# A change to a kernel

A Trainium2 kernel in raw Bass. Each change is traced through the code before it is run; then its result is given, and at the end why.

## The inputs

From the reference program:

~~~python
D_MODEL = 1024
BATCH = 1
SEQ = 256
DEPTH = 2
HEAD_DIM = 64
POOL_WINDOWS = (2, 4, 8, 16)
POOL_GROUPS = 4
POOL_GROUP_DIM = 64
POOL_WIDTH = POOL_GROUPS * POOL_GROUP_DIM
DIFF_HEADS = 4
DIFF_V_DIM = 2 * HEAD_DIM
DIFF_QK_WIDTH = DIFF_HEADS * 2 * HEAD_DIM
DIFF_WIDTH = DIFF_HEADS * DIFF_V_DIM
SB_HEADS = 4
SB_WIDTH = SB_HEADS * HEAD_DIM
FOX_HEADS = 4
FOX_WIDTH = FOX_HEADS * HEAD_DIM
N_BRANCHES = 4
BRANCH_WIDTHS = (POOL_WIDTH, DIFF_WIDTH, SB_WIDTH, FOX_WIDTH)
MIX_WIDTH = POOL_WIDTH + DIFF_WIDTH + SB_WIDTH + FOX_WIDTH
IN_SPLITS = (POOL_WIDTH,
             DIFF_QK_WIDTH, DIFF_QK_WIDTH, DIFF_WIDTH,
             SB_WIDTH, SB_WIDTH, SB_WIDTH,
             FOX_WIDTH, FOX_WIDTH, FOX_WIDTH, FOX_HEADS,
             N_BRANCHES * D_MODEL)
D_IN = sum(IN_SPLITS)
D_FF = -(-(8 * D_MODEL) // (3 * 256)) * 256
Q_BLOCK = 128
ROPE_THETA = 10000.0
NORM_EPS = 1e-6
kernel_name = 'hybrid_gated_parallel_mixers'
_drawn_inputs = setup_inputs
def setup_inputs(seed: int = 0) -> dict:
    key = jax.random.key(seed)
    ks = jax.random.split(key, 22)
    branch_row_scale = jnp.concatenate(
        [jnp.full((w,), w ** -0.5, jnp.float32) for w in BRANCH_WIDTHS])[:, None]
    return {
        'x': _normal(ks[0], (BATCH, SEQ, D_MODEL), 1.0),
        'attn_norm': 1.0 + _normal(ks[1], (DEPTH, D_MODEL), 0.02),
        'ffn_norm': 1.0 + _normal(ks[2], (DEPTH, D_MODEL), 0.02),
        'w_in': _normal(ks[3], (DEPTH, D_MODEL, D_IN), D_MODEL ** -0.5),
        'b_gate': _normal(ks[4], (DEPTH, N_BRANCHES, D_MODEL), 0.1),
        'b_forget': 3.0 + _normal(ks[5], (DEPTH, FOX_HEADS), 0.5),
        'pool_w': _normal(ks[6], (DEPTH, POOL_GROUPS, POOL_GROUP_DIM, POOL_GROUP_DIM), POOL_GROUP_DIM ** -0.5),
        'pool_scale': 1.0 + _normal(ks[7], (DEPTH, POOL_WIDTH), 0.02),
        'diff_q_norm': 1.0 + _normal(ks[8], (DEPTH, HEAD_DIM), 0.02),
        'diff_k_norm': 1.0 + _normal(ks[9], (DEPTH, HEAD_DIM), 0.02),
        'diff_subln': 1.0 + _normal(ks[10], (DEPTH, DIFF_V_DIM), 0.02),
        'lam_q1': _normal(ks[11], (DEPTH, HEAD_DIM), 0.1),
        'lam_k1': _normal(ks[12], (DEPTH, HEAD_DIM), 0.1),
        'lam_q2': _normal(ks[13], (DEPTH, HEAD_DIM), 0.1),
        'lam_k2': _normal(ks[14], (DEPTH, HEAD_DIM), 0.1),
        'fox_q_norm': 1.0 + _normal(ks[15], (DEPTH, HEAD_DIM), 0.02),
        'fox_k_norm': 1.0 + _normal(ks[16], (DEPTH, HEAD_DIM), 0.02),
        'w_branch': _normal(ks[17], (DEPTH, MIX_WIDTH, D_MODEL), 1.0) * branch_row_scale,
        'w_out': _normal(ks[18], (DEPTH, D_MODEL, D_MODEL), D_MODEL ** -0.5),
        'w_ffn_up': _normal(ks[19], (DEPTH, D_MODEL, 2 * D_FF), D_MODEL ** -0.5),
        'w_ffn_down': _normal(ks[20], (DEPTH, D_FF, D_MODEL), D_FF ** -0.5),
    }
def setup_inputs(seed=0):
    import zlib
    import numpy as np
    out = dict(_drawn_inputs(seed))
    spreads = {}
    factors = {'ffn_norm': 3.148,
     'pool_scale': 4.962,
     'diff_q_norm': 5.343,
     'diff_k_norm': 5.142,
     'diff_subln': 5.259,
     'lam_q1': 2.732,
     'lam_q2': 2.81,
     'lam_k2': 2.675,
     'fox_q_norm': 8.0,
     'fox_k_norm': 8.0}
    for name, (base, spread) in spreads.items():
        noise = np.random.default_rng([zlib.crc32(name.encode()), seed]).standard_normal(out[name].shape)
        drawn = base * np.exp(spread * noise) if base else spread * noise
        out[name] = __import__('jax').numpy.asarray(drawn.astype(out[name].dtype))
    for name, factor in factors.items():
        out[name] = (out[name] * factor).astype(out[name].dtype)
    return out
~~~

## The kernel

This version passes the check below. Parts that the changes do not touch are left out, as marked.

~~~python
import math
from contextlib import ExitStack
import numpy as np
import concourse.bass as bass
from concourse import mybir
F32 = mybir.dt.float32
F32R = mybir.dt.float32r
BF16 = mybir.dt.bfloat16
I32 = mybir.dt.int32
ALU = mybir.AluOpType
ACT = mybir.ActivationFunctionType
AX_X = mybir.AxisListType.X
P = 128
TT = 2
SEQ = TT * P
DEPTH = 2
D = 1024
KD = D // P
HD = 64
# ... lines 20 to 23 left out
OFF = dict(u=0, dq=256, dk=768, dv=1280, sq=1792, sv=2304, fk=2816, f=3328, gate=3332)
REACH = 144
LINE = 2048
# ... lines 27 to 29 left out
ITEMS = [
    ("dq", "w_in", [(OFF["dq"], 512)], KD),
# ... lines 32 to 34 left out
    ("fkfv", "w_in", [(OFF["fk"], 512)], KD),
# ... lines 36 to 38 left out
ITEMS += [(("gate", g), "w_in", [(OFF["gate"] + g * NC, NC)], KD) for g in range(8)]
# ... lines 40 to 75 left out
GROUPS = {FIRST["dq"]: 4, LAST[("out", 1)] - 3: 4, FIRST[("ffg", 0)]: 4, U - 4: 4}
# ... lines 77 to 80 left out
MASKS_AT = 12
AHEAD = 4
assert (OFF["gate"] + 8 * NC, U) == (7428, 144)
G0 = FIRST[("gate", 0)]
B0 = FIRST[("branch", 0, 0)]
O0 = FIRST[("out", 0)]
F0 = FIRST[("ffg", 0)]
JOBS = [("diff", h) for h in range(4)] + [("fox", p) for p in range(2)]
def timetable(*entries):
    table = {}
    for slot, stage, *args in entries:
        table.setdefault(slot, []).append((stage, *args))
    return table
MIXING_PE = [
# ... lines 95 to 102 stand in the diff
BIAS_AT = [G0 + 1 + 4 * g for g in range(8)]
PE_MID = {0: [("tr_norm", "attn", 1, 0), ("tr_norm", "attn", 1, 1)],
          F0 - 4: [("tr_norm", "ffn", 0, 0)],
          F0: [("tr_norm", "ffn", 1, 0), ("tr_norm", "ffn", 1, 1)]}
PE_NEXT = ("tr_norm", "attn", 0, 0)
QK_BANKS = {"dq": "TO", "dk": "AB"}
def stage_parts(stage, *args):
    if stage == "tr_norm":
        which, t, b = args
        return [((stage, which, t, b), "ABTO"[2 * t + b])]
    if stage == "tr_qk":
        return [((stage, args[0], t), QK_BANKS[args[0]][t]) for t in range(TT)]
    if stage == "tr_ss":
        return [((stage, t), "TO"[t]) for t in range(TT)]
    if stage in ("cum", "pool_a", "pool_b", "tr_forget"):
        return [((stage,), "T")]
    if stage in ("sb_scores", "sb_sums"):
        return [((stage, args[0]), "AB")]
    if stage == "sb_out":
        return [((stage, args[0]), "O")]
    if stage == "scores":
# ... lines 124 to 130 stand in the diff
STAGE_EVENTS = [e for e, _ in stage_parts(*PE_NEXT)]
for _u in range(U):
    for _s in PE_TIMETABLE.get(_u, []) + PE_MID.get(_u, []):
        STAGE_EVENTS += [e for e, _ in stage_parts(*_s)]
QUAD = 32
NQUAD = P // QUAD
FF_BLOCKS = [4] * NPAIR + [2]
FF_DONE = [FIRST[("ffu", _p)] + 4 for _p in range(NPAIR)] + [LAST["fflast"] + 1]
# ... lines 139 to 148 stand in the diff
for _s, _at in PROBS_AT.items():
    for _u, _way in zip(_at, ("probs_out", "probs_back")):
        SPREAD_AT.setdefault(_u, []).append((_s, _way))
for _p, _u in enumerate(FF_TURN):
    for _a in range(NQUAD):
        SPREAD_AT.setdefault(_u + AHEAD + _a, []).append((("act", _p), _a))
EARLY = [name for g, size in GROUPS.items() for name, last in LAST.items() if g <= last < g + size]
MIXING_ACT = [
    (4, "qk_norm", "dq"), (8, "ss"), (10, "ss_evac"), (11, "lambda_sums"), (14, "qk_norm", "dk"), (14, "sb_logs", 0),
    (14, "sb_split", 0), (16, "sb_weights", 0), (19, "svfq"), (20, "sb_logs", 1), (21, "sb_split", 1), (21, "sb_evac", 0),
# ... lines 159 to 168 stand in the diff
    (14, "qk_norm", "dk"), (14, "sb_mask", 0), (14, "sb_split", 0), (16, "turn", "dq"), (19, "sb_mask", 1),
    (20, "sb_split", 1), (22, "sb_evac", 0), (23, "qk_evac", "dq"), (24, "qk_evac", "dk"), (25, "sb_evac", 1),
    (25, "maxima", "diff", 0), (27, "softmax", "diff", 0), (27, "probs_turn", "diff", 0), (29, "pf"), (29, "fox_norm"),
    (29, "fox_forget"), (30, "maxima", "diff", 1), (32, "softmax", "diff", 1), (32, "probs_turn", "diff", 1), (32, "gate", 0),
# ... lines 173 to 183 stand in the diff
             (1, "norm_evac", "attn", 1, 0), (1, "norm_evac", "attn", 1, 1), (1, "squares", "attn", 1)]
    ffn = [(F0 - 3, "residual", "out", 0, 0), (F0 - 3, "gain", "ffn", 0, 0),
           (F0 - 3, "residual", "out", 0, 1), (F0 - 3, "gain", "ffn", 0, 1),
           (F0 - 1, "residual", "out", 1, 0), (F0 - 1, "gain", "ffn", 1, 0),
           (F0 - 1, "norm_evac", "ffn", 0, 0),
           (F0, "residual", "out", 1, 1), (F0, "gain", "ffn", 1, 1), (F0, "norm_evac", "ffn", 0, 1), (F0, "squares", "ffn", 0),
           (F0 + 1, "norm_evac", "ffn", 1, 0), (F0 + 1, "norm_evac", "ffn", 1, 1), (F0 + 1, "squares", "ffn", 1), (F0 + 2, "norm_ffn")]
    for p in range(NPAIR):
        ffn += [(FIRST[("ffu", p)], "ff_gate", p)]
    ffn += [(FF_DONE[NPAIR], "ff_gate", NPAIR)]
    for p, u in enumerate(FF_DONE):
        ffn += [(u, "ff_up", p), (FF_TURN[p], "act_turn", p), (FF_TURN[p] + 6, "act_evac", p)]
    ffn += [(U - 3, "residual", "down", 0, 0), (U - 3, "gain", "attn", 0, 0),
            (U - 3, "residual", "down", 0, 1), (U - 3, "gain", "attn", 0, 1),
# ... lines 198 to 202 left out
DVE_ORDER = evacuations(MIXING_DVE, *BRANCHES)
ACT_TIMETABLE, DVE_TIMETABLE = timetable(*ACT_ORDER), timetable(*DVE_ORDER)
def evac_events(order):
    out = []
    for _, *s in order:
        if s[0] == "norm_evac":
            out += [("norm", *s[1:])]
        elif s[0] == "pool_evac_b":
# ... lines 211 to 213 left out
        elif s[0] == "pv_evac" and s[1] == "fox":
            out += [("fox", s[2])]
        elif s[0] == "diff_evac":
            out += [("diff", s[1])]
        elif s[0] == "merged_evac":
# ... lines 219 to 250 left out
def build(nc, x, attn_norm, ffn_norm, w_in, b_gate, w_branch, w_out, w_ffn_up, w_ffn_down, consts, params, turned_x, out):
# ... lines 252 to 258 left out
    with ExitStack() as ctx:
# ... lines 260 to 270 left out
        def nth(semaphore, layer, event):
            order_in_layer = event_order[id(semaphore)]
            if layer == 0 and event in first_norm:
                return first_norm[event]
            return layer * len(order_in_layer) + order_in_layer[event] + more_in_first[id(semaphore)]
# ... lines 276 to 282 left out
        wide = sb("wide", [P, TT, 4 * D])
# ... lines 284 to 307 left out
        oT = [sb("oT_hi", [P, 10, SEQ], F32R, mixing, LINE), sb("oT_lo", [P, 10, SEQ], F32R, mixing, LINE)]
        queries = [sb(f"queries_{part}", [P, 4, SEQ], F32R, mixing, LINE) for part in ("hi", "lo")]
        keys = [sb(f"keys_{part}", [P, 4, SEQ], F32R, mixing) for part in ("hi", "lo")]
        qT = {"dq": queries, "dk": keys, "fq": queries, "fk": keys}
# ... lines 312 to 317 left out
        foxes = {"fq": fox_gained[:, :, 0:256], "fk": fox_gained[:, :, 256:512]}
# ... lines 319 to 322 left out
        forget_window = {(w, t): forget_rows[:, 8 * i + 4 * t:8 * i + 4 * t + P] for i, w in enumerate(("fq", "fk")) for t in range(TT)}
        forgets = {w: forget_rows[:, 8 * i:8 * i + P].rearrange("p (h r) -> p h r", h=4)[:, :, 0:8]
                   .rearrange("p h (t f) -> p t h f", t=TT) for i, w in enumerate(("fq", "fk"))}
        forgetsT = {"fq": queries[0][:, 2, :], "fk": keys[0][:, 2, :]}
# ... lines 327 to 331 left out
        probs_of = {"diff": [probs_diff[:, :]], "fox": [sb1[:, 0, :], sb1[:, 1, :]]}
# ... lines 333 to 340 left out
        def xn(which, t):
            at, width = {"dq": (2048, 512), "dk": (0, 512), "fq": (512, 256), "fk": (768, 256), "fox": (512, 512)}[which]
# ... lines 343 to 360 left out
        def turning(stage):
            kind = stage if isinstance(stage, str) else stage[0]
            blocks = FF_BLOCKS[stage[1]] if kind == "act" else 4
            return (*{"act": normed_place, "dq": unused, "diff": late, "merged": late}.get(kind, early), blocks)
        probs_turning = {**{("diff", h): wide[:, 0, 3072 + 384 * (h % 2):3456 + 384 * (h % 2)] for h in range(4)},
                         **{("fox", p): wide[:, 0, 3072:3840] for p in range(2)}}
        probs_spread = {**{("diff", h): wide[:, h % 2, 2048:2432] for h in range(4)},
                        ("fox", 0): wide[:, 1, 3072:3840], ("fox", 1): probs_room[:, 384:1152]}
        def probs_blocks(job):
            return probs_spread[job].rearrange("p (g i k q) -> p i k g q", g=NQUAD, i=1 if job[0] == "diff" else 2, k=3)
# ... lines 371 to 385 left out
        bank = {"A": bankAB[:, 0, :], "B": bankAB[:, 1, :], "T": bankT[:, :], "O": bankO[:, :]}
# ... lines 387 to 394 left out
        stage_done = signal("stage_done", STAGE_EVENTS, -2 * TT)
        lhs_hi = signal("lhs_hi", evac_events(ACT_ORDER), KD - 2 - 2 * TT)
        lhs_lo = signal("lhs_lo", evac_events(DVE_ORDER), KD - 2 * TT)
# ... lines 398 to 405 left out
        bias_loaded = [sem("bias_loaded0"), sem("bias_loaded1")]
# ... lines 407 to 410 left out
        squares = signal("squares", [(w, t) for w in ("dq", "dk", "fq", "fk") for t in range(TT)])
        normed = signal("normed", [(w, t) for w in ("dq", "dk", "fox") for t in range(TT)])
        rotated = signal("rotated", [(w, t) for w in ("dq", "dk", "fq", "fk") for t in range(TT)])
# ... lines 414 to 419 left out
        turned = [(w, t) for w in ("dq", "dk") for t in range(TT)] + ["fq", "fk"]
# ... lines 421 to 437 left out
        o_d_ready = signal("o_d_ready", range(4))
# ... lines 439 to 442 left out
        gate_ready = signal("gate_ready", [(g, t) for g in range(8) for t in range(TT)])
# ... lines 444 to 465 left out
        dram_probs = {(kind, h): nc.dram_tensor(f"probs_{kind}{h}", (NQUAD, QUAD, NQUAD, (1 if kind == "diff" else 2) * 96), F32, kind="Internal").ap()
# ... lines 467 to 491 left out
        def probs_from_dram(engine, layer, job):
            if job in (("diff", 2), ("diff", 3)):
                engine.wait_ge(probsT_ready, nth(probsT_ready, layer, job[1] - 2))
            if job == ("fox", 1):
                engine.wait_ge(stage_done, nth(stage_done, layer, ("pv", "diff", 3)))
# ... lines 497 to 505 left out
        def released_by(name, t):
            return {
                "dq": (normed, ("dq", t)), "pf": (u_ready, t), "dk": (normed, ("dk", t)), "ss": (ss_staged, t),
                "svfq": (squares, ("fq", t)), "fkfv": (squares, ("fk", t)), "dv": (v_ready, ("dv", t)),
                "gate": (gate_ready, (name[1], t)), "branch": (gated, (*name[1:], t)),
# ... lines 511 to 515 left out
        def _(sp):
# ... lines 517 to 531 left out
            def load_turned_x(e):
                part = slice(KD + e * 2 * SEQ, KD + (e + 1) * 2 * SEQ)
# ... lines 534 to 539 left out
            tiles = w_in[0, 2 * P:4 * P, OFF["dq"]:OFF["dq"] + NC].rearrange("(k p) n -> k p n", p=P)
# ... lines 541 to 600 left out
            for t, j in ((0, 0), (0, 1), (1, 0)):
                half = slice(j * NC, (j + 1) * NC)
# ... lines 603 to 608 left out
        def _(pool):
# ... lines 610 to 617 left out
            pool.memset(forgets["fk"][:, :, :, 0:2], 1.0).then_inc(fills_ready, 1)
# ... lines 619 to 622 left out
            for layer in range(DEPTH):
# ... lines 624 to 633 left out
                def rotate(which, t):
                    i = ("dq", "dk").index(which)
# ... lines 636 to 647 left out
                def fox_gain(which, t):
                    i = 2 + ("fq", "fk").index(which)
# ... lines 650 to 653 left out
                for which in ("dq", "dk"):
                    for t in range(TT):
                        rotate(which, t)
                for which in ("fq", "fk"):
# ... lines 658 to 676 left out
        def _(act):
# ... lines 678 to 690 left out
            def lhs_part(layer, event, dst, src, scale=None):
                ins = act.activation(dst, src, ACT.Copy) if scale is None else act.activation(dst, src, ACT.Copy, scale=scale)
                ins.then_inc(lhs_hi, 1)
# ... lines 694 to 703 left out
            def norm_evac(layer, which, t, b):
                act.wait_ge(stage_done, nth(stage_done, layer, ("tr_norm", which, t, b)))
                lhs_part(layer, ("norm", which, t, b), hT[0][:, 4 * b:4 * b + 4, t * P:(t + 1) * P],
# ... lines 707 to 711 left out
            def fox_staged(layer, which, item, c0, values):
                at = 256 * ("fq", "fk").index(which)
# ... lines 714 to 720 left out
            def qk_norm(layer, which):
                if which == "dk":
                    act.wait_ge(stage_done, nth(stage_done, layer, ("tr_ss", 1)))
# ... lines 724 to 735 left out
            def qk_evac(layer, which):
                if which in TURN_AT:
                    wait_spread(act, layer, which)
                for t in range(TT):
                    if which in TURN_AT:
                        src = spread_columns(which, t, (0, 4))
                    else:
                        act.wait_ge(stage_done, nth(stage_done, layer, ("tr_qk", which, t)))
                        src = bank[QK_BANKS[which][t]].rearrange("p (h g q) -> p h g q", h=4, g=NQUAD)
                    act.activation(by_quads(qT[which][0], (0, 4), t), src, ACT.Copy).then_inc(qkT_hi, 1)
            def pool_evac_a(layer):
                act.wait_ge(stage_done, nth(stage_done, layer, ("pool_a",)))
                act.activation(pooledT, bank["T"].rearrange("p (n q) -> p n q", n=2), ACT.Copy).then_inc(pooled, 1)
            def pool_evac_b(layer):
                act.wait_ge(stage_done, nth(stage_done, layer, ("pool_b",)))
                for pr in range(2):
                    lhs_part(layer, ("pool", pr), oT[0][:, pr, :], bank["T"][:, pr * SEQ:(pr + 1) * SEQ], psc[:, pr:pr + 1])
# ... lines 753 to 758 left out
            def ss_evac(layer):
                for t in range(TT):
                    act.wait_ge(stage_done, nth(stage_done, layer, ("tr_ss", t)))
# ... lines 762 to 774 left out
            def sb_logs(layer, pair):
                act.wait_ge(stage_done, nth(stage_done, layer, ("sb_scores", pair)))
# ... lines 777 to 784 left out
            def sb_weights(layer, pair):
                act.wait_ge(stage_done, nth(stage_done, layer, ("sb_sums", pair)))
                act.activation(sb1[:, :, :], bankAB[:, :, 0:384], ACT.Exp).then_inc(sb_w, 1)
            def sb_evac(layer, pair):
                act.wait_ge(stage_done, nth(stage_done, layer, ("sb_out", pair)))
                lhs_part(layer, ("sb", pair), oT[0][:, 6 + pair, :], bank["O"][:, 0:SEQ])
# ... lines 791 to 793 left out
            def fkfv(layer):
                fox_staged(layer, "fk", "fkfv", 0, v_f)
            def fox_evac(layer, which):
                wait_spread(act, layer, "fox")
                at = 2 * ("fq", "fk").index(which)
# ... lines 799 to 801 left out
            def forget_evac(layer):
                act.wait_ge(stage_done, nth(stage_done, layer, ("tr_forget",)))
                act.activation(forgetsT["fq"], bank["T"][:, 0:SEQ], ACT.Copy)
                act.activation(forgetsT["fk"], bank["T"][:, SEQ:2 * SEQ], ACT.Copy).then_inc(forgetsT_ready, 1)
            def softmax(layer, kind, h):
                act.wait_ge(maxed, nth(maxed, layer, (kind, h)))
                if (kind, h) != jobs[0]:
                    act.wait_ge(probs_ready, nth(probs_ready, layer, jobs[jobs.index((kind, h)) - 1]))
                for b, m in (("A", 0), ("B", 1)):
                    act.activation(expd[:, m, P:P + SEQ], bank[b][:, P:P + SEQ], ACT.Exp, bias=nmx[:, m:m + 1],
                                   accum_out=den[:, m:m + 1])
                    last = act.activation(expd[:, m, 0:P], bank[b][:, 0:P], ACT.Exp, bias=nmx[:, 2 + m:3 + m],
                                          accum_out=den[:, 2 + m:3 + m])
                last.then_inc(exped, 1)
            def probs_evac(layer, kind, h):
                wait_probs(act, layer, (kind, h))
                if layer or h >= 2:
                    act.wait_ge(stage_done, nth(stage_done, layer, ("pv", "diff", h - 2)) if h >= 2 else
                                nth(stage_done, layer - 1, ("pv", "fox", 1)))
                act.activation(probsT[:, h % 2, :].rearrange("p (k g q) -> p k g q", k=3, g=NQUAD), probs_blocks((kind, h))[:, 0, :, :, :],
                               ACT.Copy).then_inc(probsT_ready, 1)
# ... lines 823 to 829 stand in the diff
            def sigmoid(layer, n, t):
                act.wait_ge(gate_ready, nth(gate_ready, layer, (2 * n + 1, t)))
                g = wide[:, t, n * D:(n + 1) * D]
                act.activation(g, g, ACT.Sigmoid).then_inc(gate_open, 1)
            def merged_evac(layer, j):
                for t in range(TT):
                    act.wait_ge(stage_done, nth(stage_done, layer, ("tr_merged", j, t)))
                    lhs_part(layer, ("merged", j, t), hT[0][:, 4 * j:4 * j + 4, t * P:(t + 1) * P],
                             bank[("AB", "TO")[j][t]].rearrange("p (k q) -> p k q", k=4))
            def ff_gate(layer, p):
                item, width = (("ffg", p), NC) if p < NPAIR else ("fflast", 256)
                if p == 0:
                    act.wait_ge(y_ready["ffn"], nth(y_ready["ffn"], layer, "y"))
                for t in range(TT):
                    wait_item(act, layer, item, t)
# ... lines 845 to 848 left out
            def act_evac(layer, p):
                wait_spread(act, layer, ("act", p))
                for t in range(TT):
                    lhs_part(layer, ("act", p, t), by_quads(aT[0], act_blocks(p), t), spread_columns(("act", p), t, (0, FF_BLOCKS[p])))
            def nothing(*_):
                pass
            stages = dict(residual=nothing, gain=nothing, squares=row_squares, norm_ffn=nothing, norm_evac=norm_evac,
                          qk_norm=qk_norm, lambda_sums=lambda_sums, lambdas=nothing, pf=pf, sb_split=sb_split, maxima=nothing,
                          sb_mask=nothing, fox_norm=nothing,
                          fox_forget=fox_forget, qk_evac=qk_evac, cum_evac=nothing, pool_evac_a=pool_evac_a,
                          pool_evac_b=pool_evac_b, ss=ss, ss_evac=ss_evac, sb_logs=sb_logs, svfq=svfq,
                          sb_weights=sb_weights, sb_evac=sb_evac, forget_evac=forget_evac, fox_evac=fox_evac, fkfv=fkfv, dv=dv,
                          softmax=softmax, probs_evac=probs_evac, pv_evac=pv_evac, diff_norm=nothing,
                          diff_evac=diff_evac, gate=nothing, sigmoid=sigmoid, branch=nothing,
                          merged_evac=merged_evac, ff_gate=ff_gate, ff_up=nothing, turn=nothing, probs_turn=nothing, act_turn=nothing, act_evac=act_evac)
# ... lines 864 to 866 left out
            act.dma_start(raw[:, 0, 0, :], w_in[0, 0:P, OFF["dq"]:OFF["dq"] + NC]).then_inc(first_tile_loaded[0], 16)
            act.dma_start(raw[:, 0, 1, :], w_in[0, P:2 * P, OFF["dq"]:OFF["dq"] + NC]).then_inc(raw_loaded[0], 16)
# ... lines 869 to 882 left out
            for g in range(DEPTH * U):
                layer, u = divmod(g, U)
                for stage, *args in ACT_TIMETABLE.get(u, ()):
                    if g < 2 and stage in ("norm_evac", "gain", "squares") or (stage, *args) == NORM_AHEAD:
                        continue
                    stages[stage](layer, *args)
# ... lines 889 to 900 left out
        def _(vec):
# ... lines 902 to 911 left out
            def lhs_rest(layer, event, dst, src, high, scale=None):
                vec.wait_ge(lhs_hi, nth(lhs_hi, layer, event))
                if scale is None:
                    ins = vec.tensor_tensor(dst, src, high.bitcast(F32), ALU.subtract)
                else:
                    ins = vec.scalar_tensor_tensor(out=dst, in0=src, scalar=scale, in1=high.bitcast(F32),
                                                   op0=ALU.mult, op1=ALU.subtract)
                ins.then_inc(lhs_lo, 1)
# ... lines 920 to 946 left out
            def gain(layer, which, t, j):
                if layer == DEPTH:
                    return
                half = slice(j * NC, (j + 1) * NC)
# ... lines 951 to 962 left out
            def norm_evac(layer, which, t, b):
                lhs_rest(layer, ("norm", which, t, b), hT[1][:, 4 * b:4 * b + 4, t * P:(t + 1) * P],
                         bank["ABTO"[2 * t + b]].rearrange("p (k q) -> p k q", k=4),
                         hT[0][:, 4 * b:4 * b + 4, t * P:(t + 1) * P])
            def head_sums(layer, which):
                for t in range(TT):
                    vec.wait_ge(squares, nth(squares, layer, ("fk" if which == "fox" else which, t)))
# ... lines 970 to 978 left out
            def head_norm(layer, which):
                heads, n = 8, TT * 8
                if which != "dq":
# ... lines 982 to 987 left out
                rsqrt(n + TT if which == "dq" else n)
# ... lines 989 to 993 left out
                if which == "dq":
# ... lines 995 to 1027 left out
            def cum_evac(layer):
                vec.wait_ge(stage_done, nth(stage_done, layer, ("cum",)))
                cumulated = bank["T"][:, 0:8].rearrange("p (t h) -> p t h", t=TT)
# ... lines 1031 to 1035 left out
                vec.tensor_scalar(forgets["fk"][:, :, :, 2:4], forgets["fq"][:, :, :, 0:2], -1.0, None, ALU.mult) \
                    .then_inc(forget_out, 1)
            def pool_evac_b(layer):
                vec.wait_ge(lhs_hi, nth(lhs_hi, layer, ("pool", 1)))
                for pr in range(2):
                    lhs_rest(layer, ("pool", pr), oT[1][:, pr, :], bank["T"][:, pr * SEQ:(pr + 1) * SEQ], oT[0][:, pr, :],
# ... lines 1042 to 1059 left out
            def fox_evac(layer, which):
                vec.wait_ge(qkT_hi, nth(qkT_hi, layer, which))
                at = 2 * ("fq", "fk").index(which)
                for t in range(TT):
                    high, low = (by_quads(part, (0, 2), t) for part in qT[which])
                    last = vec.tensor_tensor(low, spread_columns("fox", t, (at, at + 2)), high.bitcast(F32), ALU.subtract)
# ... lines 1066 to 1075 left out
            def sb_evac(layer, pair):
                lhs_rest(layer, ("sb", pair), oT[1][:, 6 + pair, :], bank["O"][:, 0:SEQ], oT[0][:, 6 + pair, :])
            def maxima(layer, kind, h):
                vec.wait_ge(stage_done, nth(stage_done, layer, ("scores", kind, h)))
# ... lines 1080 to 1084 left out
            def softmax(layer, kind, h):
# ... lines 1086 to 1092 left out
                if kind == "diff":
# ... lines 1094 to 1097 left out
                        .then_inc(vec_step, 1)
                    vec.wait_ge(vec_step, count_step())
                    vec.scalar_tensor_tensor(out=probs_diff[:, P:P + SEQ], in0=expd[:, 1, P:P + SEQ], scalar=r[:, 1:2],
                                             in1=probs_diff[:, P:P + SEQ], op0=ALU.mult, op1=ALU.add)
                    last = vec.scalar_tensor_tensor(out=probs_diff[:, 0:P], in0=expd[:, 1, 0:P], scalar=r[:, 3:4],
                                                    in1=probs_diff[:, 0:P], op0=ALU.mult, op1=ALU.add)
                else:
                    for i in range(2):
                        vec.tensor_scalar(probs_of["fox"][i][:, P:P + SEQ], expd[:, i, P:P + SEQ], r[:, i:i + 1], None, ALU.mult)
                        last = vec.tensor_scalar(probs_of["fox"][i][:, 0:P], expd[:, i, 0:P],
                                                 r[:, 2 + i:3 + i], None, ALU.mult)
                last.then_inc(probs_ready, 1)
            def pv_evac(layer, kind, h):
                if kind == "diff":
                    vec.wait_ge(stage_done, nth(stage_done, layer, ("pv", kind, h)))
# ... lines 1113 to 1119 stand in the diff
                    ins = vec.reduce_sum(m_[:, 4 * t:4 * t + 4], scratch(t, TA).rearrange("p (h d) -> p h d", h=4), AX_X)
                ins.then_inc(vec_step, 1)
                vec.wait_ge(vec_step, count_step())
                vec.tensor_scalar(m_[:, 0:8], m_[:, 0:8], 1.0 / P, EPS, ALU.mult, ALU.add).then_inc(vec_step, 1)
                vec.wait_ge(vec_step, count_step())
                rsqrt(8)
                for t in range(TT):
                    last = vec.tensor_tensor(o_d[:, t, :, :], o_d[:, t, :, :],
                                             y_[:, 4 * t:4 * t + 4].unsqueeze(2).broadcast_to([P, 4, P]), ALU.mult)
                last.then_inc(o_normed, 1)
            def diff_evac(layer, t):
                vec.wait_ge(lhs_hi, nth(lhs_hi, layer, ("diff", t)))
                src = spread_columns("diff", t, (0, 4))
                high, low = (by_quads(part, (2, 6), t) for part in oT)
                for k in range(4):
                    last = vec.scalar_tensor_tensor(out=low[:, k, :, :], in0=src[:, k, :, :], scalar=gsub,
                                                    in1=high[:, k, :, :].bitcast(F32), op0=ALU.mult, op1=ALU.subtract)
                last.then_inc(lhs_lo, 1)
            def gate(layer, g):
                if g == 1:
# ... lines 1140 to 1145 stand in the diff
                    wait_item(vec, layer, ("gate", g), t)
                    vec.wait_ge(bias_loaded[g % 2], 16 * (4 * layer + g // 2 + 1))
                    vec.scalar_tensor_tensor(out=wide[:, t, g * NC:(g + 1) * NC], in0=item_bank(layer, ITEM_AT[("gate", g)], t),
                                             scalar=y_attn[:, t:t + 1], in1=bias[:, g % 2, :], op0=ALU.mult,
                                             op1=ALU.add).then_inc(gate_ready, 1)
            def branch(layer, j, n):
                for t in range(TT):
                    wait_item(vec, layer, ("branch", j, n), t)
                    vec.wait_ge(gate_open, nth(gate_open, layer, (n, t)))
                    g = wide[:, t, n * D + j * NC:n * D + (j + 1) * NC]
                    vec.tensor_tensor(g, item_bank(layer, ITEM_AT[("branch", j, n)], t), g, ALU.mult).then_inc(gated, 1)
            def merged_evac(layer, j):
                for t in range(TT):
                    lhs_rest(layer, ("merged", j, t), hT[1][:, 4 * j:4 * j + 4, t * P:(t + 1) * P],
# ... lines 1160 to 1183 left out
            def turn(layer, stage):
                if stage == "dq":
                    turn_blocks(layer, stage, *(rotated, ("dq", 1)), lambda t: xn("dq", t))
                elif stage == "fox":
                    turn_blocks(layer, stage, *(rotated, ("fk", 1)), lambda t: fox_gained[:, t, :])
                elif stage == "diff":
                    turn_blocks(layer, stage, *(o_normed, "normed"), lambda t: o_d[:, t, :, :].rearrange("p h d -> p (h d)"))
            def probs_turn(layer, kind, h):
                vec.wait_ge(probs_ready, nth(probs_ready, layer, (kind, h)))
                if (kind, h) not in jobs[:2]:
                    vec.wait_ge(probs_out, 16 * nth(probs_out, layer, jobs[jobs.index((kind, h)) - (2 if kind == "diff" else 1)]))
# ... lines 1195 to 1203 left out
            def act_evac(layer, p):
                for t in range(TT):
                    lhs_rest(layer, ("act", p, t), by_quads(aT[1], act_blocks(p), t),
# ... lines 1207 to 1209 left out
            stages = dict(qk_sums=qk_sums, row_mean=row_mean, residual=residual, gain=gain, squares=nothing, norm_ffn=norm_ffn, norm_evac=norm_evac,
                          qk_norm=qk_norm, lambda_sums=lambda_sums, lambdas=lambdas, pf=pf_items, sb_split=sb_split, maxima=maxima,
                          fox_forget=fox_forget, qk_evac=qk_evac, cum_evac=cum_evac, pool_evac_a=nothing,
                          pool_evac_b=pool_evac_b, ss=nothing, ss_evac=ss_evac, sb_logs=nothing, svfq=nothing,
                          sb_mask=sb_mask, fox_norm=fox_norm,
                          sb_weights=nothing, sb_evac=sb_evac, forget_evac=nothing, fox_evac=fox_evac, fkfv=nothing, dv=nothing,
                          softmax=softmax, probs_evac=nothing, pv_evac=pv_evac, diff_norm=diff_norm,
                          diff_evac=diff_evac, gate=gate, sigmoid=nothing, branch=branch,
                          merged_evac=merged_evac, ff_gate=ff_gate, ff_up=ff_up, turn=turn, probs_turn=probs_turn, act_turn=act_turn, act_evac=act_evac)
            vec.memset(warm[:, :], 0.0).then_inc(warm_ready, 1)
            def first_lo(k):
# ... lines 1221 to 1224 left out
                vec.scalar_tensor_tensor(out=hT[1][:, k, :], in0=first_x[:, k, :], scalar=first_gain[:, k:k + 1],
                                         in1=hT[0][:, k, :].bitcast(F32), op0=ALU.mult, op1=ALU.subtract).then_inc(lhs_lo, 1)
# ... lines 1227 to 1235 left out
            for g in range(DEPTH * U):
# ... lines 1237 to 1245 left out
                for stage, *args in DVE_TIMETABLE.get(u, ()):
                    if g < 2 and stage in ("norm_evac", "gain") or (stage, *args) == NORM_AHEAD:
                        continue
                    ahead = stage == "gain" and args[0] == "attn" and u > F0
                    behind = stage == "residual" and args[0] == "down" and u == 0
                    stages[stage](layer + ahead - behind, *args)
# ... lines 1252 to 1264 left out
        def _(pe):
            identity = c("ident")
            last_read = {b: None for b in "ABTO"}
            def take(banks, *freed):
                for b in banks:
                    if last_read[b] is not None:
                        sig, layer, event = last_read[b]
                        pe.wait_ge(sig, nth(sig, layer, event))
                    last_read[b] = freed
# ... lines 1274 to 1277 left out
            def product_pair(halves, start, stop):
                for a_part, b_part in ((0, 0), (0, 1), (1, 0)):
                    for dst, a, b in halves:
# ... lines 1281 to 1283 left out
            def tr_norm(layer, which, t, b):
                pe.wait_ge(hn_ready[which], nth(hn_ready[which], layer, (t, b)))
                name = "ABTO"[2 * t + b]
                take(name, lhs_lo, layer, ("norm", which, t, b))
                for k in range(4):
                    ins = pe.transpose(bank[name][:, k * P:(k + 1) * P], hn(t)[:, (4 * b + k) * P:(4 * b + k + 1) * P], identity)
                ins.then_inc(stage_done, 1)
            def tr_qk(layer, which):
                for t in range(TT):
                    pe.wait_ge(rotated, nth(rotated, layer, (which, t)))
                    name = QK_BANKS[which][t]
                    take(name, qkT_ready, layer, (which, t))
                    for k in range(4):
                        ins = pe.transpose(bank[name][:, k * P:(k + 1) * P], xn(which, t)[:, k * P:(k + 1) * P], identity)
                    ins.then_inc(stage_done, 1)
            def tr_forget(layer):
                pe.wait_ge(forget_out, nth(forget_out, layer, "aug"))
                take("T", forgetsT_ready, layer, "both")
                for i, which in enumerate(("fq", "fk")):
                    for t in range(TT):
                        at = i * SEQ + t * P
                        ins = pe.transpose(bank["T"][:, at:at + P], forget_window[which, t], identity)
                ins.then_inc(stage_done, 1)
            def tr_ss(layer):
                for t in range(TT):
                    pe.wait_ge(ss_staged, nth(ss_staged, layer, t))
                    take("TO"[t], sT_ready, layer, t)
                    for k in range(4):
                        ins = pe.transpose(bank["TO"[t]][:, k * P:(k + 1) * P], scratch(t, SQ)[:, k * P:(k + 1) * P], identity)
                    ins.then_inc(stage_done, 1)
            def cum(layer):
                pe.wait_ge(forget_out, nth(forget_out, layer, "softplus"))
                take("T", forget_out, layer, "aug")
                sp = fg[:, 4, :]
                pe.matmul(bank["T"][:, 0:8], c("minus_upto"), sp, start=True, stop=False, skip_group_check=True)
                ins = pe.matmul(bank["T"][:, 4:8], c("minus_ones"), sp[:, 0:4], start=False, stop=True, skip_group_check=True)
                ins.then_inc(stage_done, 1)
            def pool_a(layer):
# ... lines 1322 to 1324 left out
                take("T", pooled, layer, "pooled")
                for g in range(4):
                    r, at = (g % 2) * HD, (g // 2) * SEQ
                    pe.matmul(bank["T"][r:r + HD, at:at + REACH], pool_u[0][:, g * HD:(g + 1) * HD], c(f"band0_{g}"),
                              start=(g < 2), stop=False, skip_group_check=True)
                    ins = pe.matmul(bank["T"][r:r + HD, at + P:at + SEQ], pool_u[1][:, g * HD:(g + 1) * HD], c(f"band1_{g}"),
                                    start=False, stop=True, skip_group_check=True)
                ins.then_inc(stage_done, 1)
            def pool_b(layer):
                pe.wait_ge(pooled, nth(pooled, layer, "pooled"))
                take("T", lhs_lo, layer, ("pool", 1))
                for pr in range(2):
                    ins = pe.matmul(bank["T"][:, pr * SEQ:(pr + 1) * SEQ], poolw[:, pr, :], pooledT[:, pr, :],
                                    start=(pr == 0), stop=True, skip_group_check=True)
                ins.then_inc(stage_done, 1)
            def sb_scores(layer, pair):
# ... lines 1341 to 1343 left out
                take("AB", sb_w, layer, pair)
                rows = [slice(i * HD, (i + 1) * HD) for i in range(2)]
# ... lines 1346 to 1353 left out
                ins.then_inc(stage_done, 1)
            def sb_sums(layer, pair):
# ... lines 1356 to 1363 left out
                ins.then_inc(stage_done, 1)
            def sb_out(layer, pair):
                pe.wait_ge(sb_w, nth(sb_w, layer, pair))
                pe.wait_ge(v_ready, nth(v_ready, layer, ("sv", 1)))
                take("O", lhs_lo, layer, ("sb", pair))
                for i in range(2):
                    r, h = i * HD, 2 * pair + i
                    pe.matmul(bank["O"][r:r + HD, 0:SEQ], v_s[:, 0, h * HD:(h + 1) * HD], sb1[:, i, 0:SEQ],
                              start=True, stop=False, skip_group_check=True)
                    ins = pe.matmul(bank["O"][r:r + HD, P:SEQ], v_s[:, 1, h * HD:(h + 1) * HD], sb1[:, i, SEQ:SEQ + P],
                                    start=False, stop=True, skip_group_check=True)
                ins.then_inc(stage_done, 1)
            def scores(layer, kind, h):
                pe.wait_ge(masks_ready, 1)
                q, k = ("dq", "dk") if kind == "diff" else ("fq", "fk")
                for event in (("dq", 1), ("dk", 1)) if kind == "diff" else ("fq", "fk"):
# ... lines 1380 to 1382 left out
                take("AB", exped, layer, (kind, h))
                rows = [slice(i * HD, (i + 1) * HD) for i in range(2)]
# ... lines 1385 to 1388 left out
                if kind == "fox":
                    four = [slice(32 * n, 32 * n + 4) for n in (2 * h, 2 * h + 1)]
                    for i, r in enumerate(four):
                        pe.matmul(bank["AB"[i]][:, P:P + SEQ], forgetsT["fq"][r, P:SEQ], forgetsT["fk"][r, :],
                                  start=False, stop=False, skip_group_check=True)
                    for i, r in enumerate(four):
                        pe.matmul(bank["AB"[i]][:, 0:P], forgetsT["fq"][r, 0:P], forgetsT["fk"][r, 0:P],
# ... lines 1396 to 1399 left out
                    ins = pe.matmul(diagonal, masks[:, 0, :], masks[:, 1:2, :].broadcast_to([P, 2, P]),
                                    start=False, stop=True, skip_group_check=True)
                ins.then_inc(stage_done, 1)
            def pv(layer, kind, h):
                if kind == "diff":
                    pe.wait_ge(probsT_ready, nth(probsT_ready, layer, h))
                    pe.wait_ge(v_ready, nth(v_ready, layer, ("dv", 1)))
                    take("O", o_d_ready, layer, h)
                    v = [v_d[:, t, h * P:(h + 1) * P] for t in range(TT)]
                    o = bank["O"]
                    pe.matmul(o[:, 0:P], probsT[:, h % 2, 0:P], v[0], start=True, stop=False, skip_group_check=True)
                    pe.matmul(o[:, P:SEQ], probsT[:, h % 2, P:SEQ], v[0], start=False, stop=False, skip_group_check=True)
                    ins = pe.matmul(o[:, P:SEQ], probsT[:, h % 2, SEQ:SEQ + P], v[1], start=False, stop=True, skip_group_check=True)
                else:
# ... lines 1414 to 1421 stand in the diff
                        ins = pe.matmul(o[:, P:SEQ], v_f[:, 1, v], blocks[:, i, 2, :, :], start=False, stop=True,
                                        skip_group_check=True)
                ins.then_inc(stage_done, 1)
            def tr_merged(layer, j):
                for t in range(TT):
                    pe.wait_ge(merged_ready, nth(merged_ready, layer, (j, t)))
                    name = ("AB", "TO")[j][t]
                    take(name, lhs_lo, layer, ("merged", j, t))
                    for k in range(4):
                        ins = pe.transpose(bank[name][:, k * P:(k + 1) * P], merged(t)[:, (4 * j + k) * P:(4 * j + k + 1) * P], identity)
                    ins.then_inc(stage_done, 1)
            stages = dict(tr_norm=tr_norm, tr_qk=tr_qk, tr_forget=tr_forget, tr_ss=tr_ss, cum=cum, pool_a=pool_a, pool_b=pool_b,
                          sb_scores=sb_scores, sb_sums=sb_sums, sb_out=sb_out, scores=scores, pv=pv,
                          tr_merged=tr_merged)
            def lhs_of(name, k, t):
                kind = name if isinstance(name, str) else name[0]
                if kind == "branch":
                    event = (("pool", k) if k < 2 else ("diff", t) if k < 6 else ("sb", k - 6) if k < 8 else ("fox", k - 8))
                    return oT, event
# ... lines 1441 to 1451 left out
            def wait_low(layer, event):
                if nth(lhs_lo, layer, event) > reached["low"]:
                    reached["low"] = nth(lhs_lo, layer, event)
                    pe.wait_ge(lhs_lo, nth(lhs_lo, layer, event))
# ... lines 1456 to 1489 left out
            def first_unit(u):
# ... lines 1491 to 1502 left out
                def low(k):
                    pe.wait_ge(lhs_lo, k + 1)
# ... lines 1505 to 1529 left out
            for layer in range(DEPTH):
                u = 0 if layer else GROUPS[0]
                while u < U:
                    if layer == 0 and u == FIRST["dk"]:
                        pe.wait_ge(consts_loaded, 16)
                    for stage, *args in PE_TIMETABLE.get(u, ()):
                        stages[stage](layer, *args)
# ... lines 1537 to 1540 left out
                    else:
# ... lines 1542 to 1545 left out
                        for stage, *args in PE_MID.get(u, ()):
                            stages[stage](layer, *args)
# ... lines 1548 to 1558 left out
            for q in range(2):
                columns = slice(q * NC // 2, (q + 1) * NC // 2)
                take("AB"[q], lhs_lo, DEPTH - 1, ("act", NPAIR, 1))
# ... lines 1562 to 1583 left out
def turned_input(inputs):
    x = np.asarray(inputs["x"], dtype=np.float32)[0]
    gain = np.asarray(inputs["attn_norm"], dtype=np.float32)[0].reshape(KD, P).T
    tiles = x.T.reshape(KD, P, SEQ).transpose(1, 0, 2).reshape(P, KD * SEQ)
    return np.ascontiguousarray(np.concatenate([gain, tiles], axis=1))
def kernel(**inputs):
# ... lines 1590 to 1592 left out
    arrays, args = {}, []
    for name in _INS:
        a = np.ascontiguousarray(inputs[name])
        arrays[f"in_{name}_dram"] = a
        args.append(nc.dram_tensor(f"in_{name}_dram", a.shape, mybir.dt.from_np(a.dtype), kind="ExternalInput").ap())
    consts = np.concatenate(list(constant_blocks().values()), axis=1)
    arrays["consts_dram"] = consts
    args.append(nc.dram_tensor("consts_dram", consts.shape, F32, kind="ExternalInput").ap())
    arrays["params_dram"] = parameter_block(inputs)
    args.append(nc.dram_tensor("params_dram", arrays["params_dram"].shape, F32, kind="ExternalInput").ap())
    arrays["turned_x_dram"] = turned_input(inputs)
    args.append(nc.dram_tensor("turned_x_dram", arrays["turned_x_dram"].shape, F32, kind="ExternalInput").ap())
    args.append(nc.dram_tensor("out_dram", (1, SEQ, D), F32, kind="ExternalOutput").ap())
    build(nc, *args)
    r = _run(nc, [arrays], core_ids=[0])
    return r.results[0]["out_dram"]
~~~

## The check

Each version is built for the chip and then run in the instruction-level simulator with its race detector on. The run must end, and the outputs must be finite and agree with the reference within bounds. A version can fail by a data race, a semaphore race, a deadlock, NaN or inf, wrong values, a read of memory that it has not written, or a refusal by the build. The simulator fills memory that was never written with NaN and refuses most reads of bytes that still belong to an earlier tile.

## Change 1, to the kernel above

~~~diff
--- before.py
+++ after.py
@@ -95,8 +95,8 @@
     (9, "tr_ss"), (14, "sb_scores", 0), (18, "sb_sums", 0), (20, "sb_out", 0), (20, "sb_scores", 1), (23, "sb_sums", 1),
     (24, "tr_qk", "dk"), (25, "sb_out", 1), (25, "scores", "diff", 0), (30, "scores", "diff", 1), (35, "cum"),
     (35, "scores", "diff", 2), (35, "pv", "diff", 0), (37, "scores", "diff", 3), (37, "tr_forget"), (42, "pv", "diff", 1),
-    (42, "scores", "fox", 0), (47, "pv", "diff", 2), (47, "scores", "fox", 1), (47, "pool_a"), (47, "pv", "diff", 3),
-    (50, "pool_b"), (50, "pv", "fox", 0), (56, "pv", "fox", 1), (68, "tr_merged", 0), (73, "tr_merged", 1)]
+    (42, "scores", "fox", 0), (42, "pv", "diff", 2), (45, "pv", "diff", 3), (45, "pool_a"), (47, "scores", "fox", 1),
+    (47, "pool_b"), (56, "pv", "fox", 0), (56, "pv", "fox", 1), (68, "tr_merged", 0), (73, "tr_merged", 1)]
 _PE = [(0, "tr_norm", "attn", 0, 1)] + MIXING_PE + [(F0, "tr_norm", "ffn", 0, 1)]
 _PE.sort(key=lambda e: e[0])
 PE_TIMETABLE = timetable(*_PE)
@@ -124,7 +124,7 @@
         kind, h = args
         return [((stage, kind, h), "AB")]
     if stage == "pv":
-        return [((stage, *args), "O")]
+        return [((stage, *args), "T" if args == ["fox", 1] else "O")]
     if stage == "tr_merged":
         return [((stage, args[0], t), ("AB", "TO")[args[0]][t]) for t in range(TT)]
     raise ValueError(stage)
@@ -139,10 +139,10 @@
 FF_TURN = [_u + 1 for _u in FF_DONE[:-1]] + [FF_DONE[-1] + 4]
 TURN_AT = {"dq": 16, "fox": 33, "diff": 48}
 SPREAD_AT = {}
-ROWS_AT = {"dq": (20, 20), "fox": (37, 38), "diff": (53, 54)}
+ROWS_AT = {"dq": (20, 20), "fox": (36, 37), "diff": (50, 51)}
 BY_DRAM = tuple(ROWS_AT)
-PROBS_AT = {("diff", 0): (31, 33), ("diff", 1): (36, 39), ("diff", 2): (40, 42), ("diff", 3): (43, 45), ("fox", 0): (45, 47),
-            ("fox", 1): (52, 52)}
+PROBS_AT = {("diff", 0): (31, 32), ("diff", 1): (35, 36), ("diff", 2): (40, 41), ("diff", 3): (42, 43), ("fox", 0): (45, 47),
+            ("fox", 1): (51, 52)}
 for _s, _at in ROWS_AT.items():
     for _u, _way in zip(_at, ("out", "back")):
         SPREAD_AT.setdefault(_u, []).append((_s, _way))
@@ -159,10 +159,10 @@
     (21, "fkfv"), (22, "sb_weights", 1), (23, "qk_evac", "dq"), (24, "qk_evac", "dk"), (25, "sb_evac", 1), (25, "dv"),
     (27, "softmax", "diff", 0), (30, "pf"), (30, "fox_forget"), (32, "softmax", "diff", 1), (34, "probs_evac", "diff", 0),
     (36, "softmax", "diff", 2), (37, "forget_evac"), (38, "softmax", "diff", 3), (39, "fox_evac", "fq"),
-    (39, "fox_evac", "fk"), (41, "probs_evac", "diff", 1), (42, "softmax", "fox", 0), (46, "probs_evac", "diff", 2),
-    (46, "probs_evac", "diff", 3), (46, "sigmoid", 0, 0), (48, "softmax", "fox", 1), (48, "pool_evac_a"),
-    (48, "sigmoid", 0, 1), (48, "sigmoid", 1, 0), (48, "sigmoid", 1, 1), (49, "pool_evac_b"), (50, "pv_evac", "fox", 0),
-    (53, "sigmoid", 2, 1), (53, "sigmoid", 2, 0), (55, "diff_evac", 1), (55, "diff_evac", 0), (56, "pv_evac", "fox", 1),
+    (39, "fox_evac", "fk"), (41, "probs_evac", "diff", 1), (42, "probs_evac", "diff", 2), (42, "softmax", "fox", 0),
+    (44, "probs_evac", "diff", 3), (46, "pool_evac_a"), (46, "sigmoid", 0, 0), (48, "softmax", "fox", 1),
+    (48, "sigmoid", 0, 1), (48, "sigmoid", 1, 0), (48, "sigmoid", 1, 1), (49, "pool_evac_b"), (53, "sigmoid", 2, 1),
+    (53, "sigmoid", 2, 0), (55, "diff_evac", 1), (55, "diff_evac", 0), (56, "pv_evac", "fox", 0), (56, "pv_evac", "fox", 1),
     (60, "sigmoid", 3, 0), (61, "sigmoid", 3, 1), (69, "merged_evac", 0), (72, "merged_evac", 1)]
 MIXING_DVE = [
     (3, "qk_sums", "dq"), (5, "row_mean"), (5, "qk_norm", "dq"), (7, "lambda_sums"), (7, "ss_evac"), (10, "lambdas"),
@@ -173,11 +173,11 @@
     (32, "cum_evac"), (33, "maxima", "diff", 2), (33, "turn", "fox"), (36, "pv_evac", "diff", 0), (36, "gate", 1),
     (37, "softmax", "diff", 2), (37, "probs_turn", "diff", 2), (37, "maxima", "diff", 3), (39, "softmax", "diff", 3),
     (39, "probs_turn", "diff", 3), (39, "fox_evac", "fq"), (39, "fox_evac", "fk"), (40, "gate", 2), (41, "pv_evac", "diff", 1),
-    (41, "maxima", "fox", 0), (41, "softmax", "fox", 0), (41, "probs_turn", "fox", 0), (44, "gate", 3),
-    (47, "pv_evac", "diff", 2), (47, "maxima", "fox", 1), (47, "pv_evac", "diff", 3), (48, "softmax", "fox", 1),
-    (48, "probs_turn", "fox", 1), (49, "diff_norm"), (49, "turn", "diff"), (49, "gate", 4), (49, "pool_evac_b"),
-    (51, "pv_evac", "fox", 0), (52, "gate", 5), (55, "diff_evac", 1), (55, "diff_evac", 0), (56, "gate", 6),
-    (57, "pv_evac", "fox", 1), (60, "gate", 7), (69, "merged_evac", 0), (71, "merged_evac", 1)]
+    (41, "maxima", "fox", 0), (41, "pv_evac", "diff", 2), (41, "softmax", "fox", 0), (41, "probs_turn", "fox", 0),
+    (44, "gate", 3), (45, "pv_evac", "diff", 3), (46, "diff_norm"), (46, "turn", "diff"), (47, "maxima", "fox", 1),
+    (48, "softmax", "fox", 1), (48, "probs_turn", "fox", 1), (49, "gate", 4), (49, "pool_evac_b"), (52, "gate", 5),
+    (55, "diff_evac", 1), (55, "diff_evac", 0), (56, "gate", 6), (57, "pv_evac", "fox", 0), (57, "pv_evac", "fox", 1),
+    (60, "gate", 7), (69, "merged_evac", 0), (71, "merged_evac", 1)]
 def evacuations(mixing, *branches):
     norms = [(0, "residual", "down", 1, 1), (0, "gain", "attn", 1, 1),
              (0, "norm_evac", "attn", 0, 0), (0, "norm_evac", "attn", 0, 1), (0, "squares", "attn", 0),
@@ -823,7 +823,7 @@
             def pv_evac(layer, kind, h):
                 if kind == "fox":
                     act.wait_ge(stage_done, nth(stage_done, layer, ("pv", kind, h)))
-                    lhs_part(layer, ("fox", h), oT[0][:, 8 + h, :], bank["O"][:, 0:SEQ])
+                    lhs_part(layer, ("fox", h), oT[0][:, 8 + h, :], bank["OT"[h]][:, 0:SEQ])
             def diff_evac(layer, t):
                 wait_spread(act, layer, "diff")
                 lhs_part(layer, ("diff", t), by_quads(oT[0], (2, 6), t), spread_columns("diff", t, (0, 4)), gsub)
@@ -1113,7 +1113,7 @@
                     vec.tensor_copy(o_d[:, :, h, :], bank["O"][:, 0:SEQ].rearrange("p (t d) -> p t d", t=TT)) \
                         .then_inc(o_d_ready, 1)
                 else:
-                    lhs_rest(layer, ("fox", h), oT[1][:, 8 + h, :], bank["O"][:, 0:SEQ], oT[0][:, 8 + h, :])
+                    lhs_rest(layer, ("fox", h), oT[1][:, 8 + h, :], bank["OT"[h]][:, 0:SEQ], oT[0][:, 8 + h, :])
             def diff_norm(layer):
                 vec.wait_ge(o_sq, nth(o_sq, layer, "squares"))
                 for t in range(TT):
@@ -1140,6 +1140,7 @@
                     vec.wait_ge(rotated, nth(rotated, layer, ("fk", 1)))
                 if g == 6:
                     vec.wait_ge(probs_out, 16 * nth(probs_out, layer, ("fox", 1)))
+                    vec.wait_ge(stage_done, nth(stage_done, layer, ("pv", "fox", 0)))
                 if g == 2:
                     vec.wait_ge(qkT_ready, nth(qkT_ready, layer, "fk"))
                 for t in range(TT):
@@ -1414,8 +1415,8 @@
                     wait_probs(pe, layer, (kind, h))
                     blocks = probs_blocks((kind, h))
                     pe.wait_ge(v_ready, nth(v_ready, layer, ("fv", 1)))
-                    take("O", lhs_lo, layer, ("fox", h))
-                    halves = [(bank["O"][i * HD:(i + 1) * HD, :], slice((2 * h + i) * HD, (2 * h + i + 1) * HD)) for i in range(2)]
+                    take("OT"[h], lhs_lo, layer, ("fox", h))
+                    halves = [(bank["OT"[h]][i * HD:(i + 1) * HD, :], slice((2 * h + i) * HD, (2 * h + i + 1) * HD)) for i in range(2)]
                     for i, (o, v) in enumerate(halves):
                         pe.matmul(o[:, 0:SEQ], v_f[:, 0, v], blocks[:, i, 0:2, :, :], start=True, stop=False, skip_group_check=True)
                     for i, (o, v) in enumerate(halves):
~~~

### Trace

1. Hunks, in the diff's order.
 - `MIXING_PE`: `pv diff 2` 47→42, `pv diff 3` 47→45, `pool_a` 47→45 (before `scores fox 1`), `pool_b` 50→47, `pv fox 0` 50→56. Touches banks A, B, T, O and `stage_done`.
 - `stage_parts`: a bank name for `pv fox 1`.
 - `ROWS_AT`, `PROBS_AT`: slots of the DRAM round trips; `diff` rows (53, 54)→(50, 51), `fox 1` probabilities (52, 52)→(51, 52).
 - `MIXING_ACT`, `MIXING_DVE`: matching moves; `diff_norm` and `turn diff` now precede `maxima fox 1`; the fox evacuations follow `diff_evac`.
 - ACT and DVE `pv_evac`, and PE `pv`: `bank["OT"[h]]`, so `fox 1` goes to T.
 - `gate`: for `g == 6`, one more wait on `stage_done`.

2. `stage_parts` takes `(stage, *args)`, so `args` is a tuple, and `args == ["fox", 1]` compares a tuple with a list. It is always False, so the returned bank stays "O". Does that break anything? The printed consumers are `STAGE_EVENTS = [e for e, _ in ...]` and `STAGE_EVENTS += [e for e, _ in ...]`, which drop the bank. The event is `("pv", "fox", 1)` either way. The real bank is set by `take("OT"[h], ...)` and the operands. The slip is dead in the printed code.

3. Bank T for `pv fox 1`. PE users of T in order, from slot 37 to slot 73: `tr_forget` (37), `pool_a` (45), `pool_b` (47), `pv fox 1` (56), `tr_merged 1` with t=0 (73).
 `take` waits on the previous user's release: `pool_a` on `forgetsT_ready`, `pool_b` on `pooled`, `pv fox 1` on `lhs_lo` of `("pool", 1)`, and `tr_merged` on `lhs_lo` of `("fox", 1)`.
 DVE reads T only after `lhs_hi` of that event, which ACT increments on its own read, so ACT and DVE do not meet in the bank. The PSUM page of the Trainium skill counts read against read on one bank and quadrant as a collision; this wait prevents it.
 The two halves write rows 0–63 and 64–127, different quadrants, so the `start=True` clear of one half spares the other. Legal and ordered.

4. Bank O: `pv diff 1`, `pv diff 2`, `pv diff 3`, `pv fox 0`. `pv diff 2` at PE 42 waits for `o_d_ready` of diff 1, incremented at DVE 41 by `pv_evac diff 1`. `pv diff 3` waits for diff 2, also at DVE 41. `pv fox 0` waits for diff 3, DVE 45. `tr_merged 1`, t=1, waits for `lhs_lo` of `("fox", 0)`. Closed.

5. Is there a cycle at slot 42? PE runs `pv diff 1`, `scores fox 0`, `pv diff 2`. DVE 41 runs `pv_evac diff 1`, `maxima fox 0`, `pv_evac diff 2`, `softmax fox 0`: the same order. ACT runs `probs_evac diff 2` before `softmax fox 0`; the first needs `pv diff 0` (PE 35) and the DMA back at slot 41, the second needs `maxed` from DVE. `scores fox 0` takes A and B after `exped` of diff 3 (ACT 38). No edge points backwards.

6. Slots 44 to 49. ACT `probs_evac diff 3` waits for `pv diff 1` and the DMA back at 43. That DMA waits for `probsT_ready` index 1, which is ACT 41. PE 45 `pv diff 3` then runs, then `pool_a`; ACT 46 `pool_evac_a` gives `pooled`. PE 47 `scores fox 1` needs `exped` of fox 0 (ACT 42), and `pool_b` needs `pooled`. DVE 47 `maxima fox 1`, ACT 48 `softmax fox 1`, DVE 48 softmax and `probs_turn`, then ACT 49 and DVE 49 `pool_evac_b`. Consistent.

7. Can the DMA queue block on work behind its own weight loads? If unit s loads at slot s, slot s must need only PE stages at or before s.
 - 35: `diff 1` out needs DVE 32, behind `maxima diff 1`, PE 30.
 - 36: `fox` rows need DVE 33 `turn fox`, which follows `maxima diff 2`, PE 35.
 - 40, 42: DVE 37 and 39; `scores diff 3` is PE 37.
 - 45: DVE 41 `probs_turn fox 0`, behind `pv_evac diff 2`, PE 42.
 - 50: `turn diff`, DVE 46, behind `pv diff 3`, PE 45.
 - 51, 52: DVE 48, behind `scores fox 1`, PE 47; back waits for `pv diff 3`.
 All are at or before their slot. The queue's exact loop is left out.

8. Probability semaphores: out and back still alternate job by job (31, 32, 35, 36, 40, 41, 42, 43, 45, 47, 51, 52), in the order of `jobs`. Row stages keep dq, fox, diff. So no new pair of DMAs of one kind trades places; the completion waits themselves are left out.

9. `pv fox 0` now reads late. `probs_spread[("fox", 0)]` is `wide[:, 1, 3072:3840]`. `gate` 6 writes columns 3072:3584 and `gate` 7 writes 3584:4096 for both t. Is the read at PE 56 overtaken? DVE 56 has the new `vec.wait_ge(stage_done, nth(stage_done, layer, ("pv", "fox", 0)))` before either t, and gate 7 follows on the same queue. The increment rides on the last matmul of `pv fox 0`, and the Trainium skill's TensorE page says matmuls complete in program order, so all the reads are covered.
 Does this wait close a cycle? `pv fox 0` needs `o_d_ready` diff 3 (DVE 45), the DMA back at 47 and `v_ready`; none is behind gate 6. Gate 6's accumulation precedes slot 56. No cycle.

10. `probs_spread[("fox", 1)]` is `probs_room[:, 384:1152]`. Its arrival waits for `pv diff 3`. Layer 1's `probs_evac` with h<2 waits for `("pv", "fox", 1)` of layer 0. Unaffected by the move to T.
 `wide[:, h % 2, 2048:2432]`, the diff spreads, against `gate 4`: `pv_evac diff 3` (DVE 45) precedes it, and implies `probsT_ready` 3, hence that ACT's reads are over.

11. `lhs_hi` and `lhs_lo` counts come from `evac_events(ACT_ORDER)` and `evac_events(DVE_ORDER)`, in the order of the tables. Both give pool, diff 1, diff 0, fox 0, fox 1, so the numbers follow the moves. `wait_low` only waits for a value above `reached["low"]`, so reading k out of event order stays safe.

12. `diff_norm` at DVE 46: `o_sq` comes from Pool, whose lines are left out; it uses `scratch(t, TA)`, `m_`, `y_`. `turn diff` waits for `o_normed`. What else lives in the `late` place and in TA is left out. `turn diff` now runs before `scores fox 1` is consumed, and the rows come back before `fox 1` goes out. No printed line puts `sb1`, `expd`, `queries` or `keys` in that place, so no overlap is shown.

13. Weighing: every printed access is ordered, and the list-against-tuple slip does not reach an instruction. The riskiest new access is the late read of `wide[:, 1, 3072:3840]`, closed by the added wait in `gate`. The residual doubt is the unseen `late` place in step 12. The forecast is that the version passes.

Verdict before the run: it passes the check (chance of passing: 73 in 100).

### Result

The version passed the check. It also gave the right result on a Trainium2 chip.

## Why change 1 passed

A near version failed with a data race:

~~~text
RaceCondition: Single-core race (core 0)
WRITE(wide) without proper synchronization with prior op READ(wide) which is PE instruction #909, but this WRITE is only synchronized with PE instructions through #908.
Prior Instruction I-5562 :  PE Matmult wait:S[o_d_ready]>=4 out=[dt.float32@bankO_set:[[512, 64], [1, 256]]] in=[dt.float32@wide_set+7168:[[8192, 128], [32, 2], [192, 4], [1, 32]], dt.float32@v_f_set:[[512, 128], [1, 64]]] start_tensor_calc=True stop_tensor_calc=False tile_size=(128, 64) tile_position=(0, 0) 
[cut]
~~~

From that version to this one:

~~~diff
--- before.py
+++ after.py
@@ -1141,4 +1141,5 @@
                 if g == 6:
                     vec.wait_ge(probs_out, 16 * nth(probs_out, layer, ("fox", 1)))
+                    vec.wait_ge(stage_done, nth(stage_done, layer, ("pv", "fox", 0)))
                 if g == 2:
                     vec.wait_ge(qkT_ready, nth(qkT_ready, layer, "fk"))
~~~

The easiest place to break is the late read of the fox 0 probabilities. `probs_spread` puts them in `wide[:, 1, 3072:3840]`, and `pv fox 0` reads them on PE at slot 56. `gate` 6 writes `wide[:, t, 3072:3584]` on DVE at slot 56.

Before the change, DVE's `pv_evac fox 0` at slot 51 stood ahead of `gate` 6. Its `lhs_hi` wait rested on ACT's wait for that matmul. Now this evacuation is at DVE 57, behind the write, and no longer protects it.

The added `vec.wait_ge(stage_done, nth(stage_done, layer, ("pv", "fox", 0)))` does. The increment rides on the last matmul of `pv fox 0`, and the Trainium skill's TensorE page says matmuls complete in program order.

The near version lacks only that line. Its message names a PE read at `wide_set+7168`, which is 4096 + 3072, with output to `bankO` and `wait:S[o_d_ready]>=4`: the first matmul of `pv fox 0` in layer 0. It is PE #909, and the write was ordered only through #908. The writing instruction is cut from the message; it is likely `gate` 6 with t = 1. The rule, from the message: a write by one engine must be synchronised with another engine's earlier read of the same bytes.

The trace in hindsight. The forecast was right. Step 9 decided it: it placed the read at `wide[:, 1, 3072:3840]`, set `gate` 6's columns against it, and closed on the added wait. 

Step 7 rests on the left-out queue loop, step 8 on left-out DMA completion waits, step 9's "Gate 6's accumulation precedes slot 56" on left-out item positions, step 10 on the left-out placement of `probs_room`, and step 12 on the left-out `late` place and scratch.

The pass settles for this version in the simulator that none of these gave a race or deadlock. The right result on a chip is a separate observation. Step 2's list-against-tuple slip is inert, as it said.

To carry over. When a change moves a read later and moves the evacuation that followed it behind the next writer of the same buffer, check which wait of that writer still covers the read; an ordering that held only through the moved evacuation has to be replaced, here by a wait on the reader's completion.
